# A change to a kernel

A Trainium2 kernel in raw Bass. Each change is traced through the code before it is run; then its result is given, and at the end why.

## The inputs

From the reference program:

~~~python
D_MODEL = 1024
BATCH = 1
SEQ = 512
DEPTH = 1
A_GROUPS = 4
A_GROUP_DIM = 128
A_WIDTH = A_GROUPS * A_GROUP_DIM
CHUNK = 128
N_HEADS = 4
HEAD_DIM = 128
B_WIDTH = N_HEADS * HEAD_DIM
KV_LATENT = 256
ROT_DIM = HEAD_DIM // 4
IDX_HEADS = 4
IDX_DIM = 64
IDX_ROT = IDX_DIM // 4
TOPK_MAX = 256
Q_BLOCK = 128
ROPE_THETA = 500000.0
N_BRANCHES = 2
PEER_HEADS = 8
PEER_KEY_DIM = 256
PEER_HALF = PEER_KEY_DIM // 2
N_KEYS = 128
N_EXPERTS = N_KEYS * N_KEYS
PEER_TOPK = 16
PEER_BLOCK = 128
EPS = 1e-6
SPLITS = (A_WIDTH, A_WIDTH, B_WIDTH, KV_LATENT, IDX_HEADS * IDX_DIM, IDX_DIM, IDX_HEADS, N_BRANCHES * D_MODEL)
IN_WIDTH = sum(SPLITS)
SPLIT_OFFSETS = tuple(int(o) for o in np.cumsum(SPLITS)[:-1])
D_MIX = D_MODEL
NEG = -1e30
FORCE = 1e6
F_FLOOR = 1e-30
NSA_HEADS = 8
NSA_KV_GROUPS = 2
NSA_HD = 64
CMP_LEN = 32
CMP_STRIDE = 16
CMP_HID = 256
SEL_BLOCK = 64
SEL_TOPK = 16
SEL_QBLOCK = 32
WINDOW = 512
WIN_QBLOCK = 128
HG_HEADS = 4
HG_DK = 128
HG_DV = 128
HG_CHUNK = 64
def setup_inputs(seed=0):
    out = dict(first_inputs(seed))
    for name, value in second_inputs(seed + 1).items():
        if name != "x":
            out[name + "_2"] = value
    return out
def setup_inputs(seed=0):
    import zlib
    import numpy as np
    out = dict(_drawn_inputs(seed))
    spreads = {}
    factors = {'norm1_g': 2.828,
     'v_norm_g': 7.087,
     'v_norm_b': 7.105,
     'kv_norm_g': 8.0,
     'q_norm_g': 8.0,
     'k_norm_g': 8.0,
     'norm2_g': 15.238,
     'ffn1_norm_2': 6.747,
     'mix_norm_2': 4.979,
     'cmp_pos_k_2': 200.0,
     'cmp_pos_v_2': 200.0,
     'hgrn_out_norm_2': 25.679,
     'ffn2_norm_2': 25.129,
     'final_norm_2': 21.615}
    for name, (base, spread) in spreads.items():
        noise = np.random.default_rng([zlib.crc32(name.encode()), seed]).standard_normal(out[name].shape)
        drawn = base * np.exp(spread * noise) if base else spread * noise
        out[name] = __import__('jax').numpy.asarray(drawn.astype(out[name].dtype))
    for name, factor in factors.items():
        out[name] = (out[name] * factor).astype(out[name].dtype)
    return out
~~~

## The kernel

This version passes the check below. Parts that the changes do not touch are left out, as marked.

~~~python
from contextlib import ExitStack
import concourse.bass as bass
from concourse import mybir
from concourse.alu_op_type import AluOpType as ALU
ACT = mybir.ActivationFunctionType
AX = mybir.AxisListType
F32 = mybir.dt.float32
F32R = mybir.dt.float32r
I32 = mybir.dt.int32
U32 = mybir.dt.uint32
P = 128
SEQ = 512
D = 1024
KC = D // P
# ... lines 15 to 17 left out
SPARSE = 128
DENSE = SEQ - SPARSE
TOKENS = DENSE // 8
class Chip:
    def __init__(self, nc, ctx):
        self.nc, self.ctx = nc, ctx
    def sb(self, name, shape, dt=F32):
        return self.ctx.enter_context(self.nc.sbuf_tensor(name, shape, dt, align_bytes=256 if dt == F32R else 32))
    def ps(self, name, shape, dt=F32):
        return self.ctx.enter_context(self.nc.psum_tensor(name, shape, dt))
    def sem(self, name):
        return self.ctx.enter_context(self.nc.semaphore(name))
def clear_semaphores(nc, sems, no_gpsimd_drain=False):
    with nc.Block(no_gpsimd_drain=no_gpsimd_drain) as block:
        @block.sync
        def _(sp):
            numbers = sorted(s.num for s in sems)
            begin = 0
            for i in range(1, len(numbers) + 1):
                if i == len(numbers) or numbers[i] != numbers[i - 1] + 1:
                    sp.sem_clear(range(numbers[begin], numbers[i - 1] + 1))
                    begin = i
def three_products(pe, out, w_high, w_low, x_high, x_low, first, last, skip=False):
# ... lines 41 to 46 left out
        self.raw = c.sb("first_raw", [P, PANEL])
        self.landed = c.sem("first_landed")
# ... lines 49 to 56 left out
        self.landed = [c.sem("gain_landed0"), c.sem("gain_landed1")]
# ... lines 58 to 65 left out
        self.hT, self.hi, self.lo, self.ahead = hT, hi, lo, ahead
        self.gain, self.gain_landed, self.gain_count = gain
        self.high, self.split = self.sems = [c.sem(f"{name}_plain_high"), c.sem(f"{name}_plain_split")]
# ... lines 69 to 79 left out
    def low_part(self, eng, kc):
        eng.wait_ge(self.high, kc + 1)
        eng.scalar_tensor_tensor(self.lo[:, kc, :], self.hT[:, kc, :], self.gain[:, kc:kc + 1],
                                 self.hi[:, kc, :].bitcast(F32), ALU.mult, ALU.subtract).then_inc(self.split, 1)
class FirstPanel:
    def __init__(self, c, name, first, hi, lo, high, split):
        self.first, self.turn, self.hi, self.lo, self.high, self.split = first, first.loads, hi, lo, high, split
# ... lines 87 to 91 left out
    def low_part(self, dve):
        dve.wait_ge(self.begun, 1)
        dve.tensor_tensor(self.lo[:, :PIECE], self.first.raw[:, :PIECE], self.hi[:, :PIECE].bitcast(F32), ALU.subtract
                          ).then_inc(self.begun_low, 1)
        dve.wait_ge(self.high, 1)
        dve.tensor_tensor(self.lo[:, PIECE:], self.first.raw[:, PIECE:], self.hi[:, PIECE:].bitcast(F32), ALU.subtract
                          ).then_inc(self.split, 1)
# ... lines 99 to 141 left out
    def tensor(self, pe):
        pe.wait_ge(self.ones_ready, 1)
        pe.wait_ge(self.sq_added, KC - 1)
        pe.matmul(self.sum_ps[:], self.ones[:], self.stat[:, 1, :], start=True, stop=True
                  ).then_inc(self.sum_ready, 1)
# ... lines 147 to 150 left out
def ffn_stage(nc, first, name, hT, plain, up_w, down_w, norm_g, then_load=None, final=None, spare=None, then_plain=None):
    R = 3
    x_hi, x_lo = plain.hi, plain.lo
    n_up, n_hid = up_w.shape[0], up_w.shape[0] // 2
    n_all = n_up + n_hid
    with ExitStack() as ctx:
        c = Chip(nc, ctx)
        raw = c.sb(f"{name}_raw", [P, R, PANEL])
# ... lines 159 to 167 left out
        banks = [c.ps(f"{name}_bank{f}", [P, SEQ]) for f in range(KC)]
        u_ps = [banks[4:6], banks[6:8]]
        norm = NormStage(c, name, hT, norm_g, banks[0], scaled[:, 0], prod, c.sb(f"{name}_stat", [P, 2, SEQ]))
        landed = [c.sem(f"{name}_landed{s}") for s in range(R)]
# ... lines 172 to 178 left out
        if final is not None:
# ... lines 180 to 185 left out
            squared, summed, mean, root, inverse, spread_done, normed, stored, const = final_sems = [
# ... lines 187 to 197 left out
        def low_part(dve, k):
            dve.wait_ge(high, k + 1)
            dve.tensor_tensor(lo[:, k % R, :], raw_of(k), hi[:, k % R, :].bitcast(F32), ALU.subtract
                              ).then_inc(split, 1)
# ... lines 202 to 375 left out
        self.raw, self.hi, self.lo = raw, hi, lo
class PanelStream:
# ... lines 378 to 389 left out
        self.landed = [c.sem(f"{name}_landed{s}") for s in range(RING)]
        self.stored = [c.sem(f"{name}_stored{s}") for s in range(2)]
        self.high, self.split, self.product, self.active = (
            c.sem(f"{name}_{x}") for x in ("high", "split", "product", "active"))
        self.sems = [*self.landed, *self.stored, self.high, self.split, self.product, self.active]
    def take_banks(self, c, name):
        self.ps = [c.ps(f"{name}_ps{s}", [P, SEQ]) for s in range(2)]
# ... lines 397 to 399 left out
    def load(self, sp, g, k, free=True):
# ... lines 401 to 416 left out
    def sync(self, sp):
        self.start_store(sp)
        groups = self.n // RING
        for k in range(RING):
            self.load(sp, 0, k)
        self.sync_groups(sp, 0, groups - 1)
        for k in range(RING):
            self.store(sp, groups - 1, k)
        self.wait_stored(sp, self.n)
# ... lines 426 to 438 left out
    def scalar(self, act, g, k, ends):
        if not ends or g * RING + k + 2 < self.n:
            self.high_part(act, g, k + 2)
        s = k % 2
        act.wait_ge(self.product, g * RING + (k + 1 + RING))
        act.wait_ge(self.stored[s], g * (RING // 2 * 16) + 16 * (k // 2 + 1))
        act.activation(self.out[:, s, :], self.ps[s][:], self.function).then_inc(self.active, 1)
    def low(self, eng, g, k):
# ... lines 447 to 450 left out
    def tensor(self, pe, g, k, part=slice(0, KC)):
        s = k % RING
        if part.start == 0:
            pe.wait_ge(self.split, g * RING + (k + 1 + RING))
            pe.wait_ge(self.active, g * RING + (k + 1))
        for kc in range(part.start, part.stop):
            cols = slice(kc * P, (kc + 1) * P)
            last = three_products(pe, self.ps[k % 2][:], self.hi[:, s, cols], self.lo[:, s, cols],
                                  self.x_hi[:, kc, :], self.x_lo[:, kc, :], kc == 0, kc == KC - 1)
        if part.stop == KC:
            last.then_inc(self.product, 1)
class Attention:
    def __init__(self, c, name, units, ident, banks=2):
        self.units, self.ident, self.banks = units, ident, banks
# ... lines 465 to 480 left out
    def vector(self, dve, beside=None):
        n = len(self.units)
        for i in range(n + 3):
            if i < n:
# ... lines 485 to 488 left out
                dve.tensor_tensor_reduce(out=self.biased[:, i % 2, :w], in0=self.s_ps[i % 2][:, :w], in1=u["bias"],
                                         scale=1.0, scalar=-3.0e38, op0=ALU.add, op1=ALU.max,
                                         accum_out=self.top[:, i:i + 1]).then_inc(self.maxed, 1)
                dve.wait_ge(self.maxed, i + 1)
                dve.tensor_scalar(self.shift[:, i:i + 1], self.top[:, i:i + 1], -u["scale"], None, ALU.mult
                                  ).then_inc(self.shifted, 1)
# ... lines 495 to 504 left out
                    dve.tensor_tensor(inverse, inverse, u["gate"], ALU.mult).then_inc(self.gated, 1)
# ... lines 506 to 514 left out
    def scalar(self, act, beside=None):
        n = len(self.units)
        for i in range(n + 1):
            if i < n:
                w = self.units[i]["width"]
                act.wait_ge(self.shifted, i + 1)
                if i >= 2:
                    act.wait_ge(self.turned, i - 1)
                act.activation(self.probs[:, i % 2, :w], self.biased[:, i % 2, :w], ACT.Exp, scale=self.units[i]["scale"],
                               bias=self.shift[:, i:i + 1], accum_out=self.total[:, i:i + 1]
                               ).then_inc(self.exped, 1)
            if i >= 1:
                j, w = i - 1, self.units[i - 1]["width"]
                act.wait_ge(self.turned, j + 1)
                if j >= 2:
                    act.wait_ge(self.weighted, j - 1)
                act.copy(self.probsT[:, j % 2, :w], self.t_ps[j % self.banks][:, :w]).then_inc(self.copied, 1)
            if beside is not None:
                beside(i)
    def tensor(self, pe, beside=None, between=None):
        n = len(self.units)
        for i in range(n + 2):
            if i < n:
                u = self.units[i]
                if i >= 2:
                    pe.wait_ge(self.maxed, i - 1)
                pe.matmul(self.s_ps[i % 2][:, :u["width"]], u["q"], u["k"], start=True, stop=True
                          ).then_inc(self.scored, 1)
            if between is not None:
                between(i)
            if 1 <= i <= n:
                j = i - 1
                pe.wait_ge(self.exped, j + 1)
                if j >= self.banks:
                    pe.wait_ge(self.copied, j - self.banks + 1)
                for b in range(self.units[j]["width"] // P):
                    cols = slice(b * P, (b + 1) * P)
                    last = pe.transpose(self.t_ps[j % self.banks][:, cols], self.probs[:, j % 2, cols], self.ident[:])
                last.then_inc(self.turned, 1)
            if beside is not None:
                beside(i)
            if i >= 2:
                j = i - 2
                u = self.units[j]
                pe.wait_ge(self.copied, j + 1)
                if j >= 2:
                    pe.wait_ge(self.stored, j - 1)
                blocks = u["width"] // P
                for b in range(blocks):
                    last = pe.matmul(self.o_ps[j % 2][:, :u["dv"]], self.probsT[:, j % 2, b * P:(b + 1) * P],
                                     u["v"](b), start=b == 0, stop=b == blocks - 1)
                last.then_inc(self.weighted, 1)
def norm_and_project(nc, first, name, hT, x_hi, x_lo, gain, w, dst, plain, then_load=None, x_landed=None, ring=None,
                     lent=None):
    n = w.shape[0]
    R, BANKS = RING, 6
    with ExitStack() as ctx:
# ... lines 572 to 574 left out
            tiles = [c.sb(f"{name}_{x}", [P, own, PANEL], dt) for x, dt in (("raw", F32), ("hi", F32R), ("lo", F32R))]
# ... lines 576 to 580 left out
        ps = [c.ps(f"{name}_ps{i}", [P, SEQ]) for i in range(BANKS)]
        norm = NormStage(c, name, hT, gain, c.ps(f"{name}_sum", [P, SEQ]), c.sb(f"{name}_sq", [P, 2, SEQ]),
                         c.sb(f"{name}_xn", [P, 2, SEQ]), c.sb(f"{name}_stat", [P, 2, SEQ]))
        landed = [c.sem(f"{name}_landed{s}") for s in range(R)]
        high, split, product, taken = named = [c.sem(f"{name}_{x}") for x in ("high", "split", "product", "taken")]
# ... lines 586 to 595 left out
        def low_part(dve, k):
            dve.wait_ge(high, k + 1)
            dve.tensor_tensor(lo[k % R], raw_of(k), hi[k % R].bitcast(F32), ALU.subtract
                              ).then_inc(split, 1)
# ... lines 600 to 692 left out
def project_onto(nc, first, name, x_hi, x_lo, w, hT, then_load, plain):
    n, R, BANKS = w.shape[0], RING, 4
    with ExitStack() as ctx:
        c = Chip(nc, ctx)
        raw = c.sb(f"{name}_raw", [P, R, PANEL])
        hi = c.sb(f"{name}_hi", [P, R, PANEL], F32R)
        lo = c.sb(f"{name}_lo", [P, R, PANEL], F32R)
        ps = [c.ps(f"{name}_ps{i}", [P, SEQ]) for i in range(BANKS)]
        landed = [c.sem(f"{name}_landed{s}") for s in range(R)]
        high, split, product, taken = named = [c.sem(f"{name}_{x}") for x in ("high", "split", "product", "taken")]
# ... lines 703 to 731 left out
                def low_part(k):
                    dve.wait_ge(high, k + 1)
                    dve.tensor_tensor(lo[:, k % R, :], raw_of(k), hi[:, k % R, :].bitcast(F32), ALU.subtract
                                      ).then_inc(split, 1)
# ... lines 736 to 761 left out
N_HEADS = 4
# ... lines 763 to 765 left out
TILES = SEQ // P
# ... lines 767 to 770 left out
U0, V0, Q0, C0, QI0, KI0, WI0 = 0, 4, 8, 12, 14, 16, 17
# ... lines 772 to 784 left out
        self.landed, self.positions = c.sem("m1_small"), c.sem("m1_positions")
# ... lines 786 to 798 left out
class Gates:
# ... lines 800 to 802 left out
        self.raw = c.sb("gs_raw", [P, 2, PANEL])
        self.hi = c.sb("gs_hi", [P, 2, PANEL], F32R)
        self.lo = c.sb("gs_lo", [P, 2, PANEL], F32R)
        self.landed = [c.sem(f"gs_landed{s}") for s in range(2)]
        self.high, self.split, self.product, self.evicted = named = [c.sem(f"gs_{x}") for x in (
            "high", "split", "product", "evicted")]
        self.sems = [*self.landed, *named]
# ... lines 810 to 826 left out
    def low(self, pool, k):
# ... lines 828 to 836 left out
        last = three_products(pe, ps[k % 2][:], self.hi[:, k % 2, cols], self.lo[:, k % 2, cols],
                              self.x_hi[:, kc, :], self.x_lo[:, kc, :], kc == 0, kc == KC - 1)
# ... lines 839 to 848 left out
def prepare_and_select(nc, smalls, gs, gs_stored, proj, kT, vv, wi, ident, select, ya_hi, ya_lo):
    with ExitStack() as ctx:
# ... lines 851 to 870 left out
        turned = c.sb("m1_turned", [P, SEQ])
        banks = [c.ps(f"m1_bank{i}", [P, SEQ]) for i in range(4)]
        gs_ps = [c.ps(f"gs_ps{i}", [P, SEQ]) for i in range(2)]
        job_banks = [c.ps(f"m1_job{i}", [P, SEQ]) for i in range(2)]
        S = {x: c.sem(f"m1_{x}") for x in (
            "const", "masked", "gelu", "vt", "ln_var", "ln_sd", "vnorm", "seq", "sq", "job", "took", "ms", "root", "rstd",
            "half", "angle", "sines", "normed", "off", "centred", "gated", "low", "z", "relu", "added", "causal", "scored", "copied")}
# ... lines 878 to 891 left out
        with nc.Block() as block:
# ... lines 893 to 938 left out
            def _(act):
# ... lines 940 to 992 left out
                act.copy(kT[:], bank("k")[:]).then_inc(S["copied"], 1)
# ... lines 994 to 996 left out
                act.wait_ge(job, NUM["vv"] + 1)
                act.copy(vv[:].rearrange("p t n -> p (t n)"), bank("vv")[:]).then_inc(S["copied"], 1)
# ... lines 999 to 1010 left out
            def _(dve):
# ... lines 1012 to 1039 left out
                def rope(x, tile, kind):
                    take(x)
                    then(dve.tensor_tensor(tile, tile, cos[kind][:], ALU.mult))
                    dve.tensor_tensor(turned[:], bank(x)[:], sin[kind][:], ALU.mult).then_inc(took, 1)
                    dve.wait_ge(took, TOOK[x])
                    then(dve.tensor_tensor(tile, tile, turned[:], ALU.add))
                def score(n):
# ... lines 1047 to 1052 left out
                    else:
                        dve.wait_ge(S["added"], n)
                        dve.scalar_tensor_tensor(select[:, t, :w], relu[:, n % 4, :w], wi[:, t, h:h + 1],
                                                 select[:, t, :w], ALU.mult, ALU.add).then_inc(S["added"], 1)
# ... lines 1057 to 1065 left out
                def value(t):
                    dve.wait_ge(S["centred"], t + 1)
                    then(dve.tensor_tensor(vn[:, t, :], vn[:, t, :], vg[:], ALU.mult))
                    dve.tensor_tensor(vn[:, t, :], vn[:, t, :], vb[:], ALU.add).then_inc(S["vnorm"], 1)
                def gated(g):
                    dve.wait_ge(S["z"], g + 1)
                    dve.tensor_tensor(proj[:, U0 + g, :], proj[:, U0 + g, :], banks[g][:], ALU.mult
                                      ).then_inc(S["gated"], 1)
# ... lines 1074 to 1082 left out
                dve.tensor_scalar(wi[:], bank("wi")[:].rearrange("p (t n) -> p t n", t=TILES)[:, :, 0:IDX_HEADS],
                                  float(IDX_HEADS) ** -0.5, None, ALU.mult).then_inc(took, 1)
# ... lines 1085 to 1089 left out
                dve.tensor_scalar(sd[:], mv[:, :, 1], EPS, None, ALU.add).then_inc(S["ln_var"], 1)
# ... lines 1091 to 1172 left out
            def _(pe):
# ... lines 1174 to 1212 left out
                def gating(g):
                    pe.matmul(banks[g][:], ones[0:1, :], bs[:, g, :].unsqueeze(1).broadcast_to([1, TILES, P]),
                              start=True, stop=False, skip_group_check=True)
                    for t in range(TILES):
                        last = pe.matmul(banks[g][:, t * P:(t + 1) * P], vn[:, t, g * P:(g + 1) * P], wsT[:, g, :],
# ... lines 1218 to 1225 left out
                for t in range(TILES):
                    for f in range(4):
                        last = pe.transpose(banks[t][:, f * P:(f + 1) * P], proj[:, V0 + f, t * P:(t + 1) * P],
# ... lines 1229 to 1243 left out
                pe.wait_ge(S["sq"], 2 + N_HEADS)
                sums(bank("sums")[:, :TILES], (0, 1))
                for h in range(N_HEADS):
# ... lines 1247 to 1267 left out
                start("vv")
                for t in range(TILES):
                    for k in range(2):
                        last = pe.matmul(bank("vv")[:, t * P:(t + 1) * P], proj[:, C0 + k, t * P:(t + 1) * P],
# ... lines 1272 to 1277 left out
                pe.wait_ge(S["sq"], 3 + N_HEADS)
                finish(sums(bank("sum_k"), (2 + N_HEADS,)))
                parts(2)
                pe.wait_ge(S["normed"], 2)
                turn("rot_q0", R128, proj[:, Q0, :])
# ... lines 1283 to 1286 left out
                pe.wait_ge(S["normed"], 2 + N_HEADS - 1)
                turn("rot_q1", R128, proj[:, Q0 + 1, :])
                parts(6)
                turn("rot_q2", R128, proj[:, Q0 + 2, :])
                parts(6)
                pe.wait_ge(S["normed"], 2 + N_HEADS)
                turn("rot_k", R128, kT[:])
                parts(6)
                turn("rot_q3", R128, proj[:, Q0 + 3, :])
                parts(5)
                pe.wait_ge(S["masked"], 1)
                pe.wait_ge(S["vnorm"], TILES)
                gating(0)
                parts(5)
                gating(1)
                parts(5)
                gating(2)
                parts(5)
# ... lines 1305 to 1356 stand in the diff
    with ExitStack() as ctx:
        c = Chip(nc, ctx)
        raw = c.sb("mg_raw", [P, R, PANEL])
        hi = c.sb("mg_hi", [P, R, PANEL], F32R)
        lo = c.sb("mg_lo", [P, R, PANEL], F32R)
        gate = c.sb("mg_gate", [P, G, 2, SEQ])
        m = c.sb("mg_m", [P, 2, SEQ])
        pa, pb = ([c.ps(f"mg_{x}{i}", [P, SEQ]) for i in range(2)] for x in ("pa", "pb"))
# ... lines 1365 to 1378 stand in the diff
            eng.wait_ge(S["high"], k + 1)
            eng.tensor_tensor(lo[:, k % R, :], raw_of(k), hi[:, k % R, :].bitcast(F32), ALU.subtract).then_inc(done, 1)
# ... lines 1381 to 1396 stand in the diff
                def high(k):
                    act.wait_ge(landed[k % R], 16 * (k // R + min(k % R, 1)))
                    if k >= R:
                        act.wait_ge(S["product"], k - R + 1)
                    act.copy(hi[:, k % R, :], raw_of(k)).then_inc(S["high"], 1)
                def gated(n):
                    act.wait_ge(gate_landed[n % G], 16 * (n // G + 1))
                    act.activation(gate[:, n % G], gate[:, n % G], ACT.Sigmoid).then_inc(S["gated"], 1)
                panel0.high_part(act)
                high(1)
                gated(0)
                for n in range(KC):
                    high(n + 2)
                    if n + 1 < KC:
                        gated(n + 1)
                    act.wait_ge(S["merged"], n + 1)
                    act.copy(m_hi[:, n, :], m[:, n % 2, :]).then_inc(S["m_high"], 1)
                plain.wait_gain(act)
                for f in range(KC):
                    if KC + f + 2 < n_all:
                        high(KC + f + 2)
                    if 1 <= f <= plain.ahead:
                        act.wait_ge(S["taken"], f)
# ... lines 1420 to 1430 stand in the diff
                    dve.wait_ge(S["gated"], n + 1)
                    dve.tensor_tensor(now[:, 0, :], now[:, 0, :], pa[n % 2][:], ALU.mult).then_inc(S["a"], 1)
                    dve.tensor_tensor(now[:, 1, :], now[:, 1, :], pb[n % 2][:], ALU.mult).then_inc(S["b"], 1)
                    dve.wait_ge(S["a"], n + 1)
                    dve.wait_ge(S["b"], n + 1)
                    if n >= 2:
                        dve.wait_ge(S["m_split"], n - 1)
                    dve.tensor_tensor(m[:, n % 2, :], now[:, 0, :], now[:, 1, :], ALU.add
                                      ).then_inc(S["merged"], 1)
                    dve.wait_ge(S["m_high"], n + 1)
                    dve.tensor_tensor(m_lo[:, n, :], m[:, n % 2, :], m_hi[:, n, :].bitcast(F32), ALU.subtract
                                      ).then_inc(S["m_split"], 1)
                plain.wait_gain(dve)
                for f in range(KC):
                    if POOL_LOWS <= KC + f + 2 < n_all:
                        low_part(dve, KC + f + 2, S["late_split"])
                    if f:
                        plain.low_part(dve, f - 1)
                    dve.wait_ge(S["product"], KC + f + 1)
                    dve.tensor_tensor(hT[:, f, :], hT[:, f, :], ps[f % BANKS][:], ALU.add).then_inc(S["taken"], 1)
            @block.tensor
            def _(pe):
                for n in range(KC):
                    if n >= 2:
                        pe.wait_ge(S["merged"], n - 1)
                    if n:
                        wait_low(pe, n)
                    for out, y_hi, y_lo, at in ((pa[n % 2], ya_hi, ya_lo, 0), (pb[n % 2], yb_hi, yb_lo, 4)):
                        for i in range(4):
                            if n == 0:
                                panel0.wait_low(pe, at + i)
                            cols = slice((at + i) * P, (at + i + 1) * P)
                            last = three_products(pe, out[:], hi[:, n % R, cols], lo[:, n % R, cols],
                                                  y_hi[:, i, :], y_lo[:, i, :], i == 0, i == 3)
                    last.then_inc(S["product"], 1)
                for f in range(KC):
# ... lines 1467 to 1470 left out
                    for kc in range(KC):
                        if f == 0:
                            pe.wait_ge(S["m_split"], kc + 1)
                        cols = slice(kc * P, (kc + 1) * P)
                        last = three_products(pe, ps[f % BANKS][:], hi[:, k % R, cols], lo[:, k % R, cols],
                                              m_hi[:, kc, :], m_lo[:, kc, :], kc == 0, kc == KC - 1)
                    last.then_inc(S["product"], 1)
    clear_semaphores(nc, [*landed, *gate_landed, *S.values(), *panel0.sems])
def first_mixer(nc, first, gains, x_landed, hT, x_hi, x_lo, s_hi, s_lo, d, then_plain):
    with ExitStack() as ctx:
        ya_hi, ya_lo, yb_hi, yb_lo = s_hi[:, :4, :], s_lo[:, :4, :], s_hi[:, 4:, :], s_lo[:, 4:, :]
        with ExitStack() as inner:
            c = Chip(nc, inner)
            proj = c.sb("m1_proj", [P, N_PROJ1, SEQ])
            plain = Plain(c, "p1", hT, gains.of("norm1_g"), s_hi, s_lo, 0)
            kT = c.sb("m1_kT", [P, SEQ])
            vv = c.sb("m1_vv", [P, TILES, P])
            wi = c.sb("m1_wi", [P, TILES, IDX_HEADS])
            ident = c.sb("m1_ident", [P, P])
            select = proj[:, V0:V0 + TILES, :]
            gs_out = c.sb("gs_out", [P, 2, SEQ])
            gs_stored = [c.sem(f"gs_stored{s}") for s in range(2)]
            with ExitStack() as preparing:
                gs = Gates(Chip(nc, preparing), first, d["w_gates"], x_hi, x_lo, gs_out, d["gates"])
                smalls = Smalls(Chip(nc, preparing))
# ... lines 1496 to 1501 left out
                prepare_and_select(nc, smalls, gs, gs_stored, proj, kT, vv, wi, ident, select, ya_hi, ya_lo)
                clear_semaphores(nc, gs.sems)
            def wait_gates_and_load(sp):
                for s in range(2):
                    sp.wait_ge(gs_stored[s], 16 * gs.n // 2)
                first.load(sp, d["w_merge"][0])
            attend_selected(nc, proj, kT, vv, select, ident, yb_hi, yb_lo, wait_gates_and_load)
            clear_semaphores(nc, gs_stored)
        m_hi, m_lo = (Chip(nc, ctx).sb(x, [P, KC, SEQ], F32R) for x in ("m_hi", "m_lo"))
        merge_and_project(nc, first, d["w_merge"], d["gates"], d["w_o"], hT,
                          lambda sp: first.load(sp, d["peer_wq"][0]), ya_hi, ya_lo, yb_hi, yb_lo, m_hi, m_lo, then_plain)
PEER_HEADS = 8
N_KEYS = 128
PEER_TOPK = 16
# ... lines 1516 to 1518 left out
def route_tokens(nc, stream, units, qT, keys, keys_landed, iota, packed, chosen, parted):
    with ExitStack() as ctx:
        c = Chip(nc, ctx)
        ident = c.sb("rt_ident", [P, P])
# ... lines 1523 to 1530 left out
        place = c.sb("rt_place", [P, PEER_HEADS, PEER_TOPK], U32)
# ... lines 1532 to 1539 left out
        banks = [c.ps(f"rt_bank{i}", [P, SEQ]) for i in range(4)]
# ... lines 1541 to 1543 left out
        EXPS_AT, TURN_AT = share // 4, share * 2 // 3
        S = {x: c.sem(f"rt_{x}") for x in ("const", "scored", "copied", "searched", "seq", "shifted",
                                           "exped", "resulted", "turned", "stored", "listed")}
        with nc.Block() as block:
# ... lines 1548 to 1566 left out
            def _(pe):
                pe.wait_ge(keys_landed, 16)
                pe.wait_ge(S["const"], 2)
                def turn(t):
                    pe.wait_ge(S["resulted"], t + 1)
                    if t >= 1:
                        pe.wait_ge(S["stored"], t)
# ... lines 1574 to 1576 left out
                    last.then_inc(S["turned"], 1)
# ... lines 1578 to 1626 left out
            def _(dve):
# ... lines 1628 to 1645 left out
                def keep(t):
                    dve.wait_ge(S["turned"], t + 1)
                    cols = slice(t * P, (t + 1) * P)
                    dve.tensor_copy(packed[:, :, cols], out_ps[:, :3 * P].rearrange("p (i t) -> p i t", i=3)
                                    ).then_inc(S["stored"], 1)
                def list_chosen():
                    dve.wait_ge(S["resulted"], 1)
                    row, col, gate = (result[:SPARSE, i].rearrange("p h k -> p (h k)") for i in range(3))
# ... lines 1654 to 1658 left out
                    dve.tensor_copy(listed[:, 2, :].bitcast(F32), gate).then_inc(S["listed"], 2)
# ... lines 1660 to 1696 left out
                dve.wait_ge(S["stored"], TILES)
    clear_semaphores(nc, [*S.values(), keys_landed])
def build_routing(nc, stream, done, iota, packed, routing, load_ahead):
# ... lines 1700 to 1706 left out
    with ExitStack() as ctx:
# ... lines 1708 to 1712 left out
        banks = [c.ps(f"br_bank{i}", [P, 4, N_KEYS]) for i in range(4)]
        stream.take_banks(c, "bs")
        S = {x: c.sem(f"br_{x}") for x in ("picked", "hots", "product", "taken", "stored0", "stored1")}
        stored = [S["stored0"], S["stored1"]]
        with nc.Block() as block:
# ... lines 1718 to 1729 left out
            def _(dve):
                dve.sem_inc(S["picked"], 2)
                dve.sem_inc(S["hots"], 2)
                def body(it, o, step, n, k):
# ... lines 1734 to 1737 left out
                    dve.wait_ge(S["product"], n + 1)
# ... lines 1739 to 1751 left out
                pe.sem_inc(S["product"], 2)
# ... lines 1753 to 1793 left out
        self.unit = c.sb("cb_unit", [P, RING, DENSE])
# ... lines 1795 to 1798 left out
        self.sems = [*self.b_landed, *self.h_landed, *self.r_landed]
def combine_experts(nc, stream, ahead, hT, hidden, routing, chosen, parted, table, gathered, down_w, then_load, then_plain):
# ... lines 1801 to 1803 left out
    with ExitStack() as ctx:
# ... lines 1805 to 1808 left out
        unit, route = ahead.unit, ahead.route
# ... lines 1810 to 1826 left out
        with nc.Block(no_gpsimd_drain=True) as block:
# ... lines 1828 to 2017 left out
NSA_HEADS = 8
NSA_GROUPS = 2
NSA_HD = 64
CMP_LEN = 32
CMP_STRIDE = 16
# ... lines 2023 to 2028 left out
HQ, HF, HI, HG = 0, 4, 8, 12
# ... lines 2030 to 2036 left out
def project_and_compress(nc, first, gain, hT, plain, d, proj, hg, f, qp, rstd, vsel, vwin, gates, o_tok, ident, far):
    scale = float(NSA_HD) ** -0.5
    NB = CMP_BLOCKS
    BOTH = NSA_GROUPS * NB
    R = 3
# ... lines 2042 to 2048 left out
    TURN_AT = {6: (0, 1), 7: (2, 3)}
# ... lines 2050 to 2052 left out
    with ExitStack() as ctx:
        c = Chip(nc, ctx)
        raw = c.sb("p_raw", [P, R, PANEL])
        hi = c.sb("p_hi", [P, R, PANEL], F32R)
        lo = c.sb("p_lo", [P, R, PANEL], F32R)
# ... lines 2058 to 2079 left out
        S = {x: c.sem(f"cp_{x}") for x in (
            "high", "split", "product", "taken",
            "w", "hturned", "hidden", "const", "scaling", "biases", "turned", "copied", "gates", "gated", "blocks",
            "part_used", "hid", "gelu", "kc", "kcopied", "scored", "seq", "shifted", "exped", "weights", "pturned", "pcopied",
            "out", "stored", "lb", "lb_shift", "lb_exp", "sig", "nsig", "silu", "f", "key", "query")}
        landed = [c.sem(f"p_landed{i}") for i in range(R)]
        panel0 = FirstPanel(c, "p2", first, hi[:, 0, :], lo[:, 0, :], S["high"], S["split"])
        parts_landed = [c.sem(f"cp_part_landed{i}") for i in range(N_PARTS)]
        z, q, gate = (hg[:, x:x + 4, :] for x in (HF, HQ, HG))
# ... lines 2089 to 2101 left out
        with nc.Block() as block:
# ... lines 2103 to 2313 left out
            def _(dve):
# ... lines 2315 to 2319 left out
                def low_part(k):
                    dve.wait_ge(S["high"], k + 1)
                    dve.tensor_tensor(lo[:, k % R, :], raw_of(k), hi[:, k % R, :].bitcast(F32), ALU.subtract
                                      ).then_inc(S["split"], 1)
# ... lines 2324 to 2331 left out
                def fill_blocks(kv):
                    dve.wait_ge(S["taken"], kv + 1)
                    tile = (KCMP, VCMP)[kv]
                    for a in range(2):
                        tokens = proj[:, tile, CMP_STRIDE * a:CMP_STRIDE * (a + NB)]
                        place = pos[:, kv, CMP_STRIDE * a:CMP_STRIDE * (a + 1)]
# ... lines 2338 to 2346 left out
                def shift(t):
# ... lines 2348 to 2351 left out
                    for g in range(NSA_GROUPS):
                        heads = slice(4 * g, 4 * g + 4)
# ... lines 2354 to 2368 left out
                    dve.tensor_copy(o_tok[:, t, :], o_ps[:]).then_inc(S["stored"], 1)
# ... lines 2370 to 2454 left out
def attend_and_recur(nc, att, c, w_hg, then_load, proj, hg, f, qp, rstd, ident, out_norm, o_tok, x_hi, x_lo):
    HT = HG_HEADS * TILES // 2
    n_units = len(att.units)
    R, N_LAST = 2, len(HG_LAST)
    FROM = 4
    raw = c.sb("hp_raw", [P, R, PANEL])
    hi = c.sb("hp_hi", [P, R, PANEL], F32R)
    lo = c.sb("hp_lo", [P, R, PANEL], F32R)
    panel_ps = c.ps("hp_ps", [P, SEQ])
    landed = [c.sem(f"hp_landed{i}") for i in range(R)]
    kr, q, inp, gate = (hg[:, x:x + 4, :] for x in (HF, HQ, HI, HG))
# ... lines 2466 to 2476 left out
    ps = [c.ps(f"hg_ps{i}", [P, SEQ]) for i in range(2)]
    S = {x: c.sem(f"hg_{x}") for x in (
        "high", "split", "product", "taken", "gate", "gain", "zeros", "masks", "v_turned", "v_copied", "paired", "same", "scored", "doubled", "keys_doubled", "masked",
        "k_turned", "k_copied", "added", "state", "whole", "squared", "mean", "root", "inverse", "normed",
        "y_turned", "y", "y_high", "y_low", "o_turned", "o_high", "o_low")}
# ... lines 2482 to 2504 left out
    with nc.Block() as block:
# ... lines 2506 to 2538 left out
            def low_part(k):
                pool.wait_ge(S["high"], k + 1)
                pool.tensor_tensor(lo[:, k % R, :], raw[:, k % R, :], hi[:, k % R, :].bitcast(F32), ALU.subtract
                                   ).then_inc(S["split"], 1)
# ... lines 2543 to 2550 left out
        def _(pe):
# ... lines 2552 to 2658 left out
            def beside(i):
                if 0 <= i - V_AT < TILES:
                    turn_values(i - V_AT)
                if 0 <= i - SAME_AT < 4:
                    same_token(i - SAME_AT)
                if level_of(i):
                    level(*level_of(i))
                if i in K_AT:
                    turn_keys(K_AT.index(i))
                if i in WRITE_AT:
                    write(WRITE_AT.index(i))
                if i in TILE_AT:
                    whole_tile(TILE_AT.index(i))
                if 0 <= i - Y_AT < TILES:
                    turn_result(i - Y_AT)
                if i in O_AT:
                    turn_attended(O_AT.index(i))
# ... lines 2676 to 2678 left out
        def _(act):
# ... lines 2680 to 2695 left out
            def beside(i):
                if i in cast_at:
                    high_part(cast_at.index(i))
                if 0 <= i - 1 - V_AT < TILES:
                    t = i - 1 - V_AT
                    act.wait_ge(S["v_turned"], t + 1)
                    act.copy(v_tok[:, t, :], ps[t % 2][:]).then_inc(S["v_copied"], 1)
                if i - 1 in K_AT:
                    t = K_AT.index(i - 1)
                    act.wait_ge(S["k_turned"], t + 1)
                    act.copy(k_tok[t], ps[BANK_OF_K[t]][:]).then_inc(S["k_copied"], 1)
                if i - 1 in TILE_AT:
                    square(TILE_AT.index(i - 1))
                if i == MEAN_AT:
                    act.wait_ge(S["taken"], N_LAST)
                    act.activation(flat(gate), flat(gate), ACT.Silu).then_inc(S["gate"], 1)
                    act.wait_ge(S["mean"], 1)
                    act.activation(root[:], root[:], ACT.Sqrt).then_inc(S["root"], 1)
                if 0 <= i - 2 - Y_AT < TILES:
                    t = i - 2 - Y_AT
                    at = slice(t * P, (t + 1) * P)
                    act.wait_ge(S["y"], t + 1)
                    act.copy(y_hi[:, :, at], y[:, :, at]).then_inc(S["y_high"], 1)
                if i - 1 in O_AT:
                    high_attended(O_AT.index(i - 1))
# ... lines 2721 to 2743 left out
            def place(m, e):
                size = 1 << m
                shape = [P, HT, P // 2 // size, size]
                dve.wait_ge(S["masks"], 2 * m + 3)
                if m:
                    dve.wait_ge(S["masked"], 2 * (m - 1) + e + 1)
                else:
                    dve.wait_ge(S["same"], 2 * e + 2)
                to = pairs[:, e * HT:(e + 1) * HT, :].rearrange("p a (b two i) -> p a b two i", two=2, i=size)
                mask = masks[:, m].bitcast(U32).rearrange("p (b i) -> p b i", i=size).unsqueeze(1)
                dve.copy_predicated(to[:, :, :, 1, :], mask.broadcast_to(shape),
                                    ps[e][:].rearrange("p (a b i) -> p a b i", a=HT, i=size)).then_inc(S["masked"], 1)
# ... lines 2756 to 2789 left out
            def beside(i):
                if 0 <= i - 1 - SAME_AT < 4:
                    if i - 1 == SAME_AT:
                        dve.wait_ge(S["zeros"], 1)
                    place_same(i - 1 - SAME_AT)
                if level_of(i - 1):
                    double(*level_of(i - 1))
                    place(*level_of(i - 1))
                if i in last_of:
                    take(last_of.index(i))
                if i - 1 in WRITE_AT:
                    step(WRITE_AT.index(i - 1))
                if i == MEAN_AT:
                    dve.wait_ge(S["squared"], TILES)
                    dve.tensor_scalar(root[:], squares[:], 1.0 / P, EPS, ALU.mult, ALU.add).then_inc(S["mean"], 1)
                if i == MEAN_AT + 1:
                    dve.wait_ge(S["root"], 1)
                    dve.reciprocal(inverse[:], root[:]).then_inc(S["inverse"], 1)
                    dve.wait_ge(S["inverse"], 1)
                    dve.wait_ge(S["gain"], 16)
                    dve.wait_ge(S["gate"], 1)
                if 0 <= i - MEAN_AT - 2 < TILES:
                    norm(i - MEAN_AT - 2)
                if 0 <= i - 1 - Y_AT < TILES:
                    gated(i - 1 - Y_AT)
                if 0 <= i - 3 - Y_AT < TILES:
                    low_result(i - 3 - Y_AT)
                if i - 2 in O_AT:
                    low_attended(O_AT.index(i - 2))
# ... lines 2819 to 2835 left out
        def unit(t, h, branch):
            part = slice(h // 4 * NSA_HD, (h // 4 + 1) * NSA_HD)
            w, at = (t + 1) * P, (TILES - 1 - t) * P
            keys, values = ((KSEL, vsel), (KWIN, vwin))[branch - 1]
            return dict(q=proj[part, NQ0 + h % 4, t * P:(t + 1) * P], k=proj[part, keys, :w], width=w,
                        bias=far[:, at:at + w], v=lambda b: values[:, b, part], dv=NSA_HD, add=True,
                        gate=gates[:, t, 3 * h + branch:3 * h + branch + 1], scale=float(NSA_HD) ** -0.5 * slope_of(h),
                        out=o_tok[:, t, h * NSA_HD:(h + 1) * NSA_HD])
# ... lines 2844 to 2904 left out
def laid_out(inputs):
    import numpy as np
    I = {k: np.asarray(v) for k, v in inputs.items()}
# ... lines 2908 to 2966 left out
~~~

## The check

Each version is built for the chip and then run in the instruction-level simulator with its race detector on. The run must end, and the outputs must be finite and agree with the reference within bounds. A version can fail by a data race, a semaphore race, a deadlock, NaN or inf, wrong values, a read of memory that it has not written, or a refusal by the build. The simulator fills memory that was never written with NaN and refuses most reads of bytes that still belong to an earlier tile. The race detector takes semaphore waits and drains, with what follows from them, as order. Queue order serves between TensorE's matmuls and transposes, except in the row-tile case below; on another engine it does not order a compute instruction's write after an earlier compute instruction's read, whatever the distance. It also counts as data races, when nothing orders them, two engines on one PSUM bank and 32-partition quadrant, reads included; two matmuls from different row tiles of one tiling mode into one bank and quadrant; and two Pool instructions in which different Q7 cores both read or both write the same 16 partitions, the cores being counted from each operand's start partition. A wait on an engine's compute instruction covers its earlier compute instructions. Most reads of SBUF or PSUM bytes last written under another tensor's name are refused, padding included.

## Change 1, to the kernel above

~~~diff
--- before.py
+++ after.py
@@ -1305,52 +1305,67 @@
                 gating(3)
                 parts(gs.n * KC - at[0])
     clear_semaphores(nc, [*S.values(), smalls.landed, smalls.positions])
-def turn_to_features(nc, name, tok, n, hi, lo, ident):
+def attend_selected(nc, proj, kT, vv, select, ident, yb_hi, yb_lo, then_load):
     with ExitStack() as ctx:
         c = Chip(nc, ctx)
-        banks = [c.ps(f"{name}_bank{i}", [P, SEQ]) for i in range(4)]
-        turned, high, low = (c.sem(f"{name}_{x}") for x in ("turned", "high", "low"))
+        yb = c.sb("yb", [P, TILES, N_HEADS * P])
+        def unit(t, h):
+            w = (t + 1) * P
+            return dict(q=proj[:, Q0 + h, t * P:(t + 1) * P], k=kT[:, :w], width=w, bias=select[:, t, :w],
+                        v=lambda b: vv[:, b, :], dv=P, gate=None, add=False, scale=float(P) ** -0.5,
+                        out=yb[:, t, h * P:(h + 1) * P])
+        att = Attention(c, "att1", [unit(t, h) for t in range(TILES) for h in range(N_HEADS)],
+                        ident)
+        banks = [c.ps(f"yb_turn{i}", [P, SEQ]) for i in range(2)]
+        turned, high, low = named = [c.sem(f"yb_{x}") for x in ("turned", "high", "low")]
+        TURN_AT = {N_HEADS * t + 7: t for t in range(TILES - 1)}
+        LAST = TILES - 1
+        def place(x, t):
+            return x[:, :, t * P:(t + 1) * P]
+        def of_bank(t):
+            return banks[t % 2][:].rearrange("p (h s) -> p h s", s=P)
         with nc.Block() as block:
+            block.sync(then_load)
             @block.tensor
             def _(pe):
-                for f in range(n):
-                    if f >= 4:
-                        pe.wait_ge(low, f - 3)
-                    for t in range(TILES):
-                        last = pe.transpose(banks[f % 4][:, t * P:(t + 1) * P], tok[:, t, f * P:(f + 1) * P],
-                                            ident[:])
-                    last.then_inc(turned, 1)
+                def beside(i):
+                    if i in TURN_AT:
+                        t = TURN_AT[i]
+                        pe.wait_ge(att.stored, N_HEADS * (t + 1))
+                        if t >= 2:
+                            pe.wait_ge(low, t - 1)
+                        for h in range(N_HEADS):
+                            last = pe.transpose(banks[t % 2][:, h * P:(h + 1) * P], yb[:, t, h * P:(h + 1) * P], ident[:])
+                        last.then_inc(turned, 1)
+                att.tensor(pe, beside)
+                pe.wait_ge(low, LAST - 1)
+                for h in range(N_HEADS):
+                    pe.wait_ge(att.stored, N_HEADS * LAST + h + 1)
+                    last = pe.transpose(banks[LAST % 2][:, h * P:(h + 1) * P], yb[:, LAST, h * P:(h + 1) * P], ident[:])
+                last.then_inc(turned, 1)
             @block.scalar
             def _(act):
-                for f in range(n):
-                    act.wait_ge(turned, f + 1)
-                    act.copy(hi[:, f, :], banks[f % 4][:]).then_inc(high, 1)
+                def beside(i):
+                    if i - 1 in TURN_AT:
+                        t = TURN_AT[i - 1]
+                        act.wait_ge(turned, t + 1)
+                        act.copy(place(yb_hi, t), of_bank(t)).then_inc(high, 1)
+                att.scalar(act, beside)
+                act.wait_ge(turned, LAST + 1)
+                act.copy(place(yb_hi, LAST), of_bank(LAST)).then_inc(high, 1)
             @block.vector
             def _(dve):
-                for f in range(n):
-                    dve.wait_ge(high, f + 1)
-                    dve.tensor_tensor(lo[:, f, :], banks[f % 4][:], hi[:, f, :].bitcast(F32), ALU.subtract
-                                      ).then_inc(low, 1)
-    clear_semaphores(nc, [turned, high, low])
-def attend_selected(nc, proj, kT, vv, select, ident, yb_hi, yb_lo, then_load):
-    with ExitStack() as outer:
-        yb = Chip(nc, outer).sb("yb", [P, TILES, N_HEADS * P])
-        with ExitStack() as ctx:
-            c = Chip(nc, ctx)
-            def unit(t, h):
-                w = (t + 1) * P
-                return dict(q=proj[:, Q0 + h, t * P:(t + 1) * P], k=kT[:, :w], width=w, bias=select[:, t, :w],
-                            v=lambda b: vv[:, b, :], dv=P, gate=None, add=False, scale=float(P) ** -0.5,
-                            out=yb[:, t, h * P:(h + 1) * P])
-            att = Attention(c, "att1", [unit(t, h) for t in range(TILES) for h in range(N_HEADS)],
-                            ident)
-            with nc.Block() as block:
-                block.sync(then_load)
-                block.scalar(att.scalar)
-                block.vector(att.vector)
-                block.tensor(att.tensor)
-            clear_semaphores(nc, att.sems)
-        turn_to_features(nc, "yb_turn", yb, N_HEADS, yb_hi, yb_lo, ident)
+                def beside(i):
+                    if i - 2 in TURN_AT:
+                        t = TURN_AT[i - 2]
+                        dve.wait_ge(high, t + 1)
+                        dve.tensor_tensor(place(yb_lo, t), of_bank(t), place(yb_hi, t).bitcast(F32), ALU.subtract
+                                          ).then_inc(low, 1)
+                att.vector(dve, beside)
+                dve.wait_ge(high, LAST + 1)
+                dve.tensor_tensor(place(yb_lo, LAST), of_bank(LAST), place(yb_hi, LAST).bitcast(F32), ALU.subtract
+                                  ).then_inc(low, 1)
+        clear_semaphores(nc, [*att.sems, *named])
 def merge_and_project(nc, first, w_merge, gates, w_o, hT, then_load, ya_hi, ya_lo, yb_hi, yb_lo, m_hi, m_lo, plain):
     n_all, R, G, BANKS = 2 * KC, RING, 3, 4
     POOL_LOWS = KC + 2
@@ -1365,14 +1380,16 @@
         ps = [c.ps(f"wo_ps{i}", [P, SEQ]) for i in range(BANKS)]
         landed = [c.sem(f"mg_landed{i}") for i in range(R)]
         gate_landed = [c.sem(f"mg_gate_landed{i}") for i in range(G)]
-        S = {x: c.sem(f"mg_{x}") for x in ("high", "split0", "pool_split", "late_split", "product", "gated", "a", "b",
+        S = {x: c.sem(f"mg_{x}") for x in ("high", "split0", "early_split", "pool_split", "late_split", "product", "gated", "a", "b",
                                            "merged", "m_high", "m_split", "taken")}
         panel0 = FirstPanel(c, "mg", first, hi[:, 0, :], lo[:, 0, :], S["high"], S["split0"])
         def raw_of(k):
             return raw[:, k % R, :] if k else first.raw[:]
         def wait_low(eng, k):
-            if k < POOL_LOWS:
-                eng.wait_ge(S["pool_split"], k)
+            if k == 1:
+                eng.wait_ge(S["early_split"], 1)
+            elif k < POOL_LOWS:
+                eng.wait_ge(S["pool_split"], k - 1)
             else:
                 eng.wait_ge(S["late_split"], k - POOL_LOWS + 1)
         def low_part(eng, k, done):
@@ -1381,16 +1398,17 @@
         with nc.Block() as block:
             @block.sync
             def _(sp):
-                for k in range(n_all):
+                def load_gates(n):
+                    if n >= G:
+                        sp.wait_ge(S["merged"], n - G + 1)
+                    sp.dma_start(gate[:, n % G], gates[2 * n:2 * n + 2].rearrange("n p s -> p n s")
+                                 ).then_inc(gate_landed[n % G], 16)
+                for k in range(1, n_all):
                     if k > R:
                         wait_low(sp, k - R)
-                    if k:
-                        sp.dma_start(raw[:, k % R, :], w_merge[k] if k < KC else w_o[k - KC]).then_inc(landed[k % R], 16)
-                    if k < KC:
-                        if k >= G:
-                            sp.wait_ge(S["merged"], k - G + 1)
-                        sp.dma_start(gate[:, k % G], gates[2 * k:2 * k + 2].rearrange("n p s -> p n s")
-                                     ).then_inc(gate_landed[k % G], 16)
+                    sp.dma_start(raw[:, k % R, :], w_merge[k] if k < KC else w_o[k - KC]).then_inc(landed[k % R], 16)
+                    if k <= KC:
+                        load_gates(k - 1)
                 then_load(sp)
             @block.scalar
             def _(act):
@@ -1420,11 +1438,12 @@
                         plain.high_part(act, f - 1)
             @block.gpsimd
             def _(pool):
-                for k in range(1, POOL_LOWS):
+                for k in range(2, POOL_LOWS):
                     low_part(pool, k, S["pool_split"])
             @block.vector
             def _(dve):
                 panel0.low_part(dve)
+                low_part(dve, 1, S["early_split"])
                 for n in range(KC):
                     now = gate[:, n % G]
                     dve.wait_ge(S["product"], n + 1)
~~~

### Trace

1. Hunks in order.
 - `turn_to_features` goes: four banks, semaphores turned/high/low, its own block.
 - `attend_selected` becomes one block: `yb`, `Attention`, two new PSUM banks `yb_turn0/1`, semaphores `yb_turned/high/low`, `beside` callbacks on PE, ACT and DVE, tails for tile 3, and one clear.
 - `merge_and_project`: new semaphore `early_split`; `wait_low` renumbered.
 - The sync loop starts at k=1 and loads gates n=k-1 after panel k.
 - Pool starts at panel 2; DVE does panel 1's low part.

2. PSUM space. The `Attention` banks are used as `s_ps[i % 2]`, `t_ps[j % self.banks]` with banks=2, and `o_ps[j % 2]`: six. Two more make eight, the count the Trainium skill's PSUM page gives. `prepare_and_select` holds its eight in a context that closes first, and `merge_and_project` opens later. The allocation in `__init__` is left out; the indices used point to eight. SBUF does not grow: `yb` already lived beside the attention tensors.

3. PE schedule. N_HEADS=4 and TILES=4, so there are 16 units and `TURN_AT = {7:0, 11:1, 15:2}`. PE's loop runs i=0..17, so all three keys occur. At i=7 PE waits `att.stored >= 4`. Is one increment made per unit? `pe.wait_ge(self.stored, j - 1)` guards reuse of `o_ps[j % 2]`, last used by unit j-2, so unit u brings the count to u+1. Units 0..3 are needed. Before `beside(7)`, PE has issued weighted products for units 0..4 (j=i-2 through i=6). Nothing PE still owes at i=7 feeds unit 3.

4. Can DVE reach those stores? DVE's loop has n+3=19 trips, so a finished unit trails by at most three: unit 3 at i=6. Trip 6 begins with score 6, which PE issued at its i=6. For t=1, PE i=11 needs 8, unit 7, DVE i=10, score 10 already issued. For t=2, PE i=15 needs 12, unit 11, DVE i=14, score 14 already issued. The exact store lines are left out, but the trip count bounds the lag.

5. ACT and DVE callbacks. ACT trips are 0..16; turns are taken at 8, 12, 16, all inside. DVE takes them at 9, 13, 17, inside 0..18. Is there a cycle at t=0? DVE `beside(9)` waits `high >= 1`; ACT reaches it at trip 8 after `shifted >= 9` (DVE trip 8), `turned >= 8` (PE i=8) and `weighted >= 6` (PE i=7). PE i=8 needs `exped >= 8` and `copied >= 6`, from ACT trips 7 and 6. None depends on DVE completing trip 9. For t=2, ACT trip 16 needs `att.turned >= 16`, PE i=16, which needs `exped >= 16` from ACT trip 15, and `weighted >= 14`, unit 13 at PE i=15. PE i=15's callback needs stored 12 and `low >= 1`, given at DVE trips 14 and 9. DVE `beside(17)` then gets high 3. No cycle.

6. Tail. PE leaves the loop and waits `low >= 2` (DVE trip 13), then `stored >= 13, 14, 15, 16`. The last is at DVE trip 18 at latest, after `beside(17)`, which needs only ACT trip 16. PE increments turned to 4; ACT copies and raises high to 4; DVE subtracts and raises low to 4. Counts are 4 each.

7. Bank safety. Tile 0 uses bank 0, tile 1 bank 1, tile 2 bank 0 after `low >= 1`, tile 3 bank 1 after `low >= 2`. DVE's subtract waits `high`, so `low` covers ACT's read too, and ACT and DVE never read one bank together. PE's write precedes ACT through `turned`. Four transposes into one bank accumulate nothing, so clearing `has_written` bits is harmless, as the PSUM page of the Trainium skill explains.

8. Data placement. Transposing `yb[:, t, h*P:(h+1)*P]` puts features by tokens at bank columns h*128..; `of_bank` views [P,4,128]; `place` selects `[:, :, t*128:(t+1)*128]` of a [P,4,512] view. Element (p,h,s) goes to column t*128+s of head h, the removed layout. All dims after the first step inside the partition. The subtract has one PSUM and one SBUF input, legal on VectorE. Does anyone else read `s_hi[:, 4:, :]` or `s_lo` meanwhile? The attention units read `proj`, `kT`, `vv`, `select`; sync only waits and loads the first panel. Earlier readers ended in previous blocks. `yb` is written under its own name, ordered by `stored`.

9. Removed names. No printed line still calls `turn_to_features`; its only printed call is in the rewritten function. `named` and `att.sems` are cleared after the block.

10. `wait_low` numbering. POOL_LOWS=10. Pool handles k=2..9 and gives counts 1..8, so panel k needs k-1: k=2 →1, k=5 →4, k=9 →8. Panel 1 needs `early_split` 1. DVE's late parts begin at f=0, k=10, needing `late_split` 1. All match. PE's lines 1467 to 1470 are left out; whether they go through `wait_low` cannot be read.

11. Panel 1 on DVE. `low_part(dve, 1, ...)` waits `high >= 2`: ACT increments once in panel 0's high part and again in `high(1)`, which needs only panel 1's DMA. DVE has no earlier duty except `panel0.low_part`, and product 1 does not need it to go further. PE n=1 waits `early_split`. Reuse of slot 1: ACT's `high(1+R)` waits product 2, which follows `early_split`; Pool's write of `lo` slot 1 waits that high. The raw slot's DMA at k=R+1 calls `wait_low(sp, 1)`. Does a Pool count stand in for DVE's read anywhere? That branch uses `early_split` itself, so the read is covered.

12. Sync order. Now: panel 1, gates 0, panel 2, gates 1, ..., panel 8, gates 7, panels 9..15: all eight gates once. Gate n waits merged n-2 from n=3: gate 3 waits 1, gate 7 waits 5. ACT consumes high(1), gated(0), high(2), gated(1), ..., the same order. Could panel n+1's wait block gate n? It needs the low part of panel n+1-R, whose high part ACT issued earlier; and `high(n+1)` precedes `gated(n)` anyway. Gate 3 needs merged 1: gated(0), product 1, both earlier. For panel 8, `high(8)` is in ACT trip 6 before `gated(7)`, consistent. Slot reuse: merged n-2 means DVE's add that read gate n-3 is finished, the slot's last reader.

13. Weighing. No fault appears. The riskiest new access is tile 2's transposes into `banks[0]` while ACT and DVE could still read tile 0; `if t >= 2: pe.wait_ge(low, t - 1)` closes it, with DVE's wait on `high`. The second risk, the renumbered `pool_split`, closes in step 10 for every printed wait. Residual doubt lies in left-out lines. The forecast is a pass.

Verdict before the run: it passes the check (chance of passing: 88 in 100).

### Result

The version passed the check. It also gave the right result on a Trainium2 chip.

## Why change 1 passed

A near version failed with a data race:

~~~text
PsumBankConflict: PSUM bank conflict (core 0): Activation READ(yb_turn1) and the earlier PE WRITE(yb_turn1) both use PSUM bank 7, partitions 0-31, and nothing orders them: the earlier instruction is PE instruction #1049 and engine Activation is only synchronized with PE instructions through #1048.
Prior Instruction I-2423 :  PE Matmult wait:S[att1_stored]>=14 out=[dt.float32@yb_turn1_set+128:[[512, 128], [1, 128]]] in=[dt.float32@m1_ident_set:[[128, 128], [1, 128]], dt.float32@yb_set+1664:[[2048, 128], [1, 128]]] start_tensor_calc=True stop_tensor_calc=True is_transpose=True tile_size=(128, 128) tile_position=(0, 0)  update:S[yb_turned]++1
[cut]
~~~

From that version to this one (the hunks that bear on the fault; one other is left out):

~~~diff
--- before.py
+++ after.py
@@ -1342,6 +1342,6 @@
                 for h in range(N_HEADS):
                     pe.wait_ge(att.stored, N_HEADS * LAST + h + 1)
-                    pe.transpose(banks[LAST % 2][:, h * P:(h + 1) * P], yb[:, LAST, h * P:(h + 1) * P], ident[:]
-                                 ).then_inc(turned, 1)
+                    last = pe.transpose(banks[LAST % 2][:, h * P:(h + 1) * P], yb[:, LAST, h * P:(h + 1) * P], ident[:])
+                last.then_inc(turned, 1)
             @block.scalar
             def _(act):
@@ -1352,8 +1352,6 @@
                         act.copy(place(yb_hi, t), of_bank(t)).then_inc(high, 1)
                 att.scalar(act, beside)
-                for h in range(N_HEADS):
-                    one = slice(h, h + 1)
-                    act.wait_ge(turned, LAST + h + 1)
-                    act.copy(place(yb_hi, LAST, one), of_bank(LAST, one)).then_inc(high, 1)
+                act.wait_ge(turned, LAST + 1)
+                act.copy(place(yb_hi, LAST), of_bank(LAST)).then_inc(high, 1)
             @block.vector
             def _(dve):
@@ -1365,9 +1363,7 @@
                                           ).then_inc(low, 1)
                 att.vector(dve, beside)
-                for h in range(N_HEADS):
-                    one = slice(h, h + 1)
-                    dve.wait_ge(high, LAST + h + 1)
-                    dve.tensor_tensor(place(yb_lo, LAST, one), of_bank(LAST, one), place(yb_hi, LAST, one).bitcast(F32),
-                                      ALU.subtract).then_inc(low, 1)
+                dve.wait_ge(high, LAST + 1)
+                dve.tensor_tensor(place(yb_lo, LAST), of_bank(LAST), place(yb_hi, LAST).bitcast(F32), ALU.subtract
+                                  ).then_inc(low, 1)
         clear_semaphores(nc, [*att.sems, *named])
 def merge_and_project(nc, first, w_merge, gates, w_o, hT, then_load, ya_hi, ya_lo, yb_hi, yb_lo, m_hi, m_lo, plain):
~~~

The easiest place to break is the tail for tile 3, where PE, ACT and DVE meet in `banks[LAST % 2]`, that is `yb_turn1`. Four transposes fill one bank, each behind its own `pe.wait_ge(att.stored, N_HEADS * LAST + h + 1)`. What keeps it right is the single `last.then_inc(turned, 1)` after the loop, met by `act.wait_ge(turned, LAST + 1)`: ACT reads only when all four are done. DVE then waits `high`, 4, after ACT's whole copy.

The near version put `.then_inc(turned, 1)` on every transpose, and ACT waited `LAST + h + 1`. The message shows it: the PE write waits `att1_stored>=14` and lands at `yb_turn1_set+128`, so it is h=1 (3*4+1+1=14, 1*128). ACT is synchronized through #1048, likely h=0's transpose, and reads while #1049 is unordered. The column ranges differ, but the bank is the same. The deciding rule is in the message ("both use PSUM bank 7, partitions 0-31, and nothing orders them"). The Trainium skill's PSUM page agrees: two engines on one bank and quadrant collide even at disjoint columns. By the same rule, DVE's per-head read beside ACT's next copy is likely a conflict too; the printed message does not show it. The near version on a chip: not run.

The trace in hindsight. Step 7 decided it, with step 6's tail counts: it orders PE before ACT by `turned`, ACT before DVE by `high`, and reuse by `low`. It did not spell out that one increment after four transposes is what matters. Recounted: stored 4, 8 and 12 for the turns at 7, 11 and 15; `low` 2 at DVE trip 13; `pool_split` 1 to 8 for panels 2 to 9; gates 0 to 7, gate 7 behind merged 5. Step 2's six attention banks, step 4's store timing, step 10's PE waits and step 11's first `high` increment rested on left-out lines; the pass shows that none of them hid a fault, though not the exact trips or lines, and the message's bank 7 fits eight banks.

To carry over. When a tail hands one PSUM bank between engines in per-head slices, check that the producer has finished every slice in that bank and quadrant before the reader's wait can pass; disjoint columns do not separate TensorE writes from ScalarE or VectorE reads.
